# A change to a kernel

A Trainium2 kernel in Tile. Each change is traced through the code before it is run; then its result is given, and at the end why.

## The inputs

From the reference program:

~~~python
D_MODEL = 1024
BATCH = 1
SEQ = 256
DEPTH = 1
D_MIX = D_MODEL
HEAD_DIM = 64
NSA_HEADS = 8
NSA_KV_HEADS = 2
NSA_WIDTH = NSA_HEADS * HEAD_DIM
KV_W = NSA_KV_HEADS * HEAD_DIM
CONV_GROUPS = 8
CONV_WIDTH = D_MIX - NSA_WIDTH
CONV_K = 3
CMP_BLK = 32
CMP_STRIDE = 16
SEL_BLK = 64
SEL_TOPN = 8
WINDOW = 512
Q_BLK = 64
FORCE_SCORE = 1e4
REL_BUCKETS = 32
REL_MAX_DIST = 128
PEER_HEADS = 8
PEER_NKEYS = 128
PEER_EXPERTS = PEER_NKEYS * PEER_NKEYS
PEER_QDIM = 128
PEER_TOPK = 16
PEER_CHUNK = 128
EPS = 1e-6
IN_SIZES = (NSA_WIDTH, KV_W, KV_W, KV_W, KV_W, KV_W, KV_W, NSA_HEADS * 3,
            CONV_WIDTH, CONV_WIDTH, CONV_WIDTH)
IN_COLS = sum(IN_SIZES)
SPLIT_POINTS = tuple(int(v) for v in np.cumsum(IN_SIZES)[:-1])
kernel_name = 'hybrid_nsa_shortconv_peer'
_drawn_inputs = setup_inputs
def setup_inputs(seed: int = 0) -> dict:
    key = jax.random.key(seed)
    ks = jax.random.split(key, 24)
    L, D, dh = DEPTH, D_MODEL, HEAD_DIM
    def nrm(k, shape, s):
        return jax.random.normal(k, shape, jnp.float32) * s
    def gain(k, shape):
        return 1.0 + 0.05 * jax.random.normal(k, shape, jnp.float32)
    return {
        'x': nrm(ks[0], (BATCH, SEQ, D), 1.0),
        'c': nrm(ks[1], (BATCH, D), 1.0),
        'ln_mix_g': gain(ks[2], (L, D)),
        'ln_ffn_g': gain(ks[3], (L, D)),
        'w_mod': nrm(ks[4], (L, D, 6 * D), 0.5 * D ** -0.5),
        'b_mod': nrm(ks[5], (L, 6 * D), 0.02),
        'w_in': nrm(ks[6], (L, D, IN_COLS), D ** -0.5),
        'cmp_pe_k': nrm(ks[7], (L, CMP_BLK, dh), 0.1),
        'cmp_pe_v': nrm(ks[8], (L, CMP_BLK, dh), 0.1),
        'cmp_wk1': nrm(ks[9], (L, CMP_BLK * dh, dh), (CMP_BLK * dh) ** -0.5),
        'cmp_wk2': nrm(ks[10], (L, dh, dh), dh ** -0.5),
        'cmp_wv1': nrm(ks[11], (L, CMP_BLK * dh, dh), (CMP_BLK * dh) ** -0.5),
        'cmp_wv2': nrm(ks[12], (L, dh, dh), dh ** -0.5),
        'conv_w': nrm(ks[13], (L, CONV_K, 1, CONV_WIDTH), CONV_K ** -0.5),
        'norm_attn_g': gain(ks[14], (L, NSA_WIDTH)),
        'norm_conv_g': gain(ks[15], (L, CONV_WIDTH)),
        'w_out': nrm(ks[16], (L, D_MIX, D), D_MIX ** -0.5),
        'peer_wq': nrm(ks[17], (L, D, PEER_HEADS * PEER_QDIM), D ** -0.5),
        'peer_keys': nrm(ks[18], (L, PEER_HEADS, 2, PEER_NKEYS, PEER_QDIM // 2), (PEER_QDIM // 2) ** -0.5),
        'peer_u': nrm(ks[19], (L, PEER_EXPERTS, D), D ** -0.5),
        'peer_v': nrm(ks[20], (L, PEER_EXPERTS, D), PEER_HEADS ** -0.5),
        'rel_table': nrm(ks[21], (REL_BUCKETS, NSA_HEADS), 0.5),
        'ln_final_g': gain(ks[22], (D,)),
    }
def setup_inputs(seed=0):
    import zlib
    import numpy as np
    out = dict(_drawn_inputs(seed))
    spreads = {}
    factors = {'ln_ffn_g': 4.015,
     'cmp_pe_k': 8.0,
     'cmp_pe_v': 3.886,
     'norm_attn_g': 4.927,
     'norm_conv_g': 4.572}
    for name, (base, spread) in spreads.items():
        noise = np.random.default_rng([zlib.crc32(name.encode()), seed]).standard_normal(out[name].shape)
        drawn = base * np.exp(spread * noise) if base else spread * noise
        out[name] = __import__('jax').numpy.asarray(drawn.astype(out[name].dtype))
    for name, factor in factors.items():
        out[name] = (out[name] * factor).astype(out[name].dtype)
    return out
~~~

## The kernel

This version passes the check below. Parts that the changes do not touch are left out, as marked.

~~~python
import math
from contextlib import ExitStack
from itertools import chain, zip_longest
import numpy as np
import concourse.bass as bass
import concourse.tile as tile
from concourse import mybir
from concourse.masks import make_identity
F32 = mybir.dt.float32
F32R = mybir.dt.float32r
F16 = mybir.dt.float16
I32 = mybir.dt.int32
U32 = mybir.dt.uint32
AF = mybir.ActivationFunctionType
OP = mybir.AluOpType
AX = mybir.AxisListType.X
PSUM = bass.MemoryType.PSUM
DRAM = bass.MemoryType.DRAM
T = 256
D = 1024
KT_ = 8
INTER = (0, 4, 1, 5, 2, 6, 3, 7)
H = 8
NE = 128
XA = 28
XG = 62
XL = 92
NL = NE - 3
LISTS = ((0, 64, 36, 13, 48), (64, NL, 35, 12, 47))
XM = 100
# ... lines 31 to 44 left out
def layer(nc, tc, d, dbg=None):
    V, S, G, E, Q = nc.vector, nc.scalar, nc.gpsimd, nc.tensor, nc.sync
    es = ExitStack()
    def pool(name, bufs=1, space=None, stack=es, side=None):
        kw = {"space": space} if space is not None else {}
        if side:
            kw["side"] = side
        return stack.enter_context(tc.tile_pool(name=name, bufs=bufs, **kw))
    def show(name, ap):
        if dbg and name in dbg:
            Q.dma_start(dbg[name], ap)
    def mm(out, lhsT, rhs, start, stop):
        E.matmul(out, lhsT, rhs, start=start, stop=stop)
# ... lines 58 to 61 left out
    lists, room_v = {}, []
    def gather(out, rows, ix):
        G.indirect_dma_start(out=out, out_offset=None, in_=rows, in_offset=bass.IndirectOffsetOnAxis(ap=ix, axis=0))
    def weights(src, n=D):
        if isinstance(src, int):
            raw = room_v.pop(0)()
            gather(raw, vrows, lists["v"][:, src:src + 1])
        else:
            raw = wst.tile([128, n], F32, name="wraw", bufs=4)
            Q.dma_start(raw, src)
        return raw
    def mod_tile(j, k):
        return d["w_mod"][k * 128:(k + 1) * 128, j * D:(j + 1) * D]
    lanes = {}
    def in_order(ins):
        eng = ins.ins.engine
        if lanes is not None:
            if eng in lanes:
                lanes.pop(eng).close()
            lanes[eng] = ExitStack()
            lanes[eng].enter_context(tc.issue_after(ins.ins))
    def split(raw, name="w", p=wst, bufs=3, low=V):
        n = raw.shape[1]
        hi = p.tile([128, n], F32R, name=name + "hi", tag=name + "hi", bufs=bufs)
        lo = p.tile([128, n], F32R, name=name + "lo", bufs=bufs)
        if act_busy[0]:
            act_busy[0] -= 1
            V.tensor_copy(hi, raw)
        else:
            in_order(S.copy(hi, raw))
        in_order(low.tensor_sub(lo, raw, hi.bitcast(F32)))
# ... lines 93 to 95 left out
    def put(src, n=D, low=V, use=None, room=lambda: True):
        order.append((src, n, use or (lambda raw: ready.append(split(raw, low=low))), room))
    def put_out(k):
        put(d["w_out"][k], D, use=lambda raw: outs.append(split(raw, "wo", f, 5)), room=lambda: len(outs) < 5)
    def load():
        while order:
            src, n, use, room = order[0]
            col = isinstance(src, int) and taken.index(src) % 7 < 3
            if sum(c == col for *_, c in raws) >= (3 if col else RAW):
                break
            order.pop(0)
            raws.append((weights(src, n), use, room, col))
    def ahead(n=3):
        load()
        while raws and len(ready) < n and raws[0][2]():
            raw, use, *_ = raws.pop(0)
            use(raw)
            load()
    def next_weights():
        ahead()
        return ready.pop(0)
    for i in (4, 5, 0, 1, 2, 3):
        put(win[i])
    for k in range(0, KT_, 2):
        put(wv[:, k * 280:(k + 2) * 280], 560)
    for i in (6, 7):
        put(win[i])
    for c in range(4):
        for i in (16, 12, 8):
            put(win[i + c], low=G if (3 * c + (16 - i) // 4) % 2 else V)
        if c > 1:
            for k in (2 * c, 2 * c + 1):
                put_out(k)
    put_out(0)
    for k in range(1, 4):
        put(d["w_out"][k])
    for h in range(H):
# ... lines 133 to 140 stand in the diff
    for e0, _, n0, m0, m1 in LISTS:
        both, alone = list(range(e0 + m0, e0 + n0)), list(range(e0, e0 + m0)) + list(range(e0 + n0, e0 + m1))
        taken += both[:2] + [q for two in zip_longest(both[2:], alone) for q in two if q is not None]
    for q in taken:
        put(q)
    hs = ExitStack()
    hp_ = pool("hT", stack=hs, side="right")
# ... lines 148 to 155 left out
    xn = f.tile([128, 2, D], F32, name="x")
    for a in range(2):
        Q.dma_start(xn[:, a], d["x"][a * 128:(a + 1) * 128])
# ... lines 159 to 163 left out
    S.preload_act_table_set("natural_log_exp_and_others")
# ... lines 165 to 168 left out
    def rstd_steps(out, sums, n, name, rest=None, p=None):
        w = sums.shape[1]
        t = (p or aw).tile([128, 4, w], F32, name=name, bufs=1)
        V.tensor_scalar(t[:, 0], sums, 1.0 / n, EPS if rest is None else rest, op0=OP.mult, op1=OP.add)
        S.activation(t[:, 1], t[:, 0], AF.Ln)
        S.activation(t[:, 2], t[:, 1], AF.Exp, scale=-0.5)
# ... lines 175 to 185 left out
    def rstd(*args):
        for _ in rstd_steps(*args):
            pass
    cact = const.tile([128, KT_], F32, name="cact")
    ct = f.tile([128, KT_], F32, name="ct")
    S.activation(ct, vec[:, V_C:V_C + 8], AF.Exp, scale=-1.0)
    V.tensor_scalar(ct, ct, 1.0, None, op0=OP.add)
    V.reciprocal(ct, ct)
    V.tensor_mul(cact, vec[:, V_C:V_C + 8], ct)
    def gather_mod(acc, w, k):
        if k == 0:
            return V.tensor_scalar(acc, w, cact[:, 0:1], None, op0=OP.mult)
        else:
            return V.scalar_tensor_tensor(acc, w, cact[:, k:k + 1], acc, op0=OP.mult, op1=OP.add)
# ... lines 200 to 205 left out
    def mod_vec(j, acc, vb):
        o = const.tile([128, KT_], F32, name="mod%d" % j)
        V.tensor_add(o, mod_cols(acc, 0, KT_, "scc", 1), vec[:, vb:vb + KT_])
        return o
    def row_bias(row, out, queue=Q):
        queue.dma_start(out, bass.AP(tensor=d["rows"].tensor, offset=d["rows"].offset + row * D, ap=[[0, 128], [1, D]]))
    def mod_rows(acc, out, bias, psp, tag):
        for n in range(2):
            p = psp.tile([128, 512], F32, name=tag, bufs=2)
            mm(p, ones, acc[:, n * 512:(n + 1) * 512], True, True)
            V.tensor_add(out[:, n * 512:(n + 1) * 512], p, bias[:, n * 512:(n + 1) * 512])
    def macc():
        return f.tile([128, D], F32, name="macc", bufs=4)
    ms1 = f.tile([128, 2], F32, name="ms1")
    r1 = f.tile([128, 2], F32, name="r1")
# ... lines 221 to 223 left out
    rstd(r1, ms1, D, "rs1")
    xT = f.tile([128, KT_, T], F32, name="xT", tag="xT")
    for a in range(2):
        S.activation(xs[a], xn[:, a], AF.Copy, scale=r1[:, a:a + 1])
    for k in range(0, KT_, 2):
# ... lines 229 to 237 left out
    mm(p, rels.rearrange("p r h -> p (r h)"), oneh, True, True)
# ... lines 239 to 243 left out
    for k in range(KT_):
        gather_mod(acc, weights(mod_tile(1, k)), k)
    A1 = const.tile([128, KT_], F32, name="A1")
    sh1 = const.tile([128, KT_], F32, name="sh1")
    pA = mod_cols(acc, 0, KT_)
    acc = macc()
    for k in range(KT_ - 1):
        gather_mod(acc, weights(mod_tile(0, k)), k)
        if k == 4:
            V.tensor_add(A1, pA, vec[:, V_SC1:V_SC1 + KT_])
            V.scalar_tensor_tensor(A1, A1, 1.0, vec[:, V_G1:V_G1 + 8], op0=OP.add, op1=OP.mult)
    w = weights(mod_tile(0, KT_ - 1))
    for k0, k1 in ((0, 2), (2, KT_)):
        cs = slice(k0 * 128, k1 * 128)
        V.scalar_tensor_tensor(acc[:, cs], w[:, cs], cact[:, KT_ - 1:KT_], acc[:, cs], op0=OP.mult, op1=OP.add)
    ahead(1)
    hT = [hp_.tile([128, KT_, T], F32R, name=n) for n in ("hhi", "hlo")]
    for k0, k1 in ((0, 2), (2, KT_)):
        V.tensor_add(sh1[:, k0:k1], mod_cols(acc, k0, k1), vec[:, V_SH1 + k0:V_SH1 + k1])
        for k in range(k0, k1, 2):
            t = aw.tile([128, 2, T], F32, name="ht", tag="pts", bufs=2)
            for i in range(2):
                S.activation(hT[0][:, k + i], xT[:, k + i], AF.Identity, scale=A1[:, k + i:k + i + 1],
                             bias=sh1[:, k + i:k + i + 1])
            V.tensor_scalar(t[:, 0], xT[:, k], A1[:, k:k + 1], sh1[:, k:k + 1], op0=OP.mult, op1=OP.add)
            S.activation(t[:, 1], xT[:, k + 1], AF.Identity, scale=A1[:, k + 1:k + 2], bias=sh1[:, k + 1:k + 2])
            for i in range(2):
                V.tensor_sub(hT[1][:, k + i], t[:, i], hT[0][:, k + i].bitcast(F32))
    def prod3(out, whi, wlo, k_w, k_h, first, last, n=T, off=0):
        hh, hl = hT[0][:, k_h, off:off + n], hT[1][:, k_h, off:off + n]
        mm(out, whi[:, k_w * 128:(k_w + 1) * 128], hh, first, False)
        mm(out, whi[:, k_w * 128:(k_w + 1) * 128], hl, False, False)
        mm(out, wlo[:, k_w * 128:(k_w + 1) * 128], hh, False, last)
    accs = {j: macc() for j in (2, 3, 4)}
    def side_mods():
        tiles = [(j, k) for j in (2, 3, 4) for k in range(KT_)]
        def load(n):
            if n < len(tiles):
                w = f.tile([128, D], F32, name="mraw", bufs=2)
                Q.dma_start(w, mod_tile(*tiles[n]))
                loaded.append(w)
# ... lines 285 to 288 left out
        for n, (j, k) in enumerate(tiles):
            if n:
                load(n + 1)
            w = loaded.pop(0)
            if n < 8 or k == 0:
                in_order(gather_mod(accs[j], w, k))
            else:
                in_order(S.activation(w, w, AF.Copy, scale=cact[:, k:k + 1]))
                G.tensor_add(accs[j], accs[j], w)
# ... lines 298 to 300 left out
    def more_side(n):
        while nside[0] < n:
            next(side, None)
            nside[0] += 1
    def project():
        whi, wlo = next_weights()
        p = ps.tile([128, T], F32, name="pj", bufs=2)
        for k in range(KT_):
            prod3(p, whi, wlo, k, k, k == 0, k == KT_ - 1)
# ... lines 310 to 318 left out
    for s in range(2):
        Y = f.tile([128, 4, 144], F32, name="Y%d" % s)
        G.memset(Y, 0.0)
        p = project()
        Q.dma_start(Y[:, 2, 0:16], d["pe"][:, s])
# ... lines 324 to 327 left out
        Ys.append(Y)
        if s == 0:
            for i in range(2):
                Q.dma_start(cw1[i], d["cw1"][:, i])
            Q.dma_start(cw2, d["cw2"])
    def compress(s):
        hp = ps.tile([64, 3, 16], F32, name="pt", bufs=2)
        for j in range(16):
            ya = Ys[s][:, 0:3, j:j + 128].rearrange("p g (n e) -> p g n e", e=8)[:, :, :, 0]
            mm(hp, cw1[s][:, j, :], ya, j == 0, j == 15)
# ... lines 338 to 346 left out
        S.activation(t[:, 2], t[:, 1], AF.Exp, scale=-2.0 * math.sqrt(2.0 / math.pi))
# ... lines 348 to 350 left out
        G.memset(hid, 0.0)
# ... lines 352 to 371 left out
    def keys(b):
# ... lines 373 to 377 left out
        for _ in zip_longest(*gens):
# ... lines 379 to 410 left out
    V.tensor_scalar(gate, gate, 1.0, None, op0=OP.add)
    V.reciprocal(gate, gate)
    rowi = f.tile([128, 1], F32, name="rowi")
    G.iota(rowi, pattern=[[0, 1]], base=0, channel_multiplier=1, allow_small_or_imprecise_dtypes=True)
    V.tensor_scalar(rowi, rowi, 31.0, None, op0=OP.is_ge)
# ... lines 416 to 423 left out
    class Unit:
# ... lines 425 to 428 left out
        def scores(self, g):
# ... lines 430 to 439 left out
            self.heads.append((sc, aw.tile([128, 2, T], F32, name="Sb", bufs=3)))
# ... lines 441 to 509 left out
    def out_products(p, m, w, a, cs, ks):
        ts = slice(a * 128, (a + 1) * 128)
        for k in ks:
            mm(p, m[0][:, k, ts], w[k][0][:, cs], k == 0, False)
            mm(p, m[0][:, k, ts], w[k][1][:, cs], False, False)
            mm(p, m[1][:, k, ts], w[k][0][:, cs], False, k == 3)
    gt1 = macc()
    def add_out(p, r, a, cs):
        t = aw.tile([128, 512], F32, name="cot", bufs=2)
        t = t[:, :cs.stop - cs.start]
        V.scalar_tensor_tensor(t, p, r[:, a:a + 1], gt1[:, cs], op0=OP.mult, op1=OP.mult)
        V.tensor_add(xn[:, a, cs], xn[:, a, cs], t)
    def conv():
        bias = aw.tile([128, D], F32, name="mbias", tag="junk", bufs=1)
# ... lines 524 to 529 left out
        for c in range(4):
# ... lines 531 to 548 left out
            S.activation(mc[0][:, c], oc, AF.Copy, scale=gc)
# ... lines 550 to 558 left out
            if c == 3:
# ... lines 560 to 562 left out
                for a in range(2):
                    mm(p[:, a:a + 1], sums[:, a * 128:(a + 1) * 128], ones[:, 0:1], True, True)
# ... lines 565 to 567 left out
        for a in range(2):
            for n in range(2):
                cs = slice(n * 512, n * 512 + 512)
                p = ps.tile([128, 512], F32, name="pj", bufs=2)
                out_products(p, mc, outs, a, cs, range(4))
                yield
                add_out(p, rc, a, cs)
# ... lines 575 to 579 left out
    next(fill)
    for u, unit in enumerate(units):
        after = units[u + 1] if u + 1 < len(units) else None
        before = units[u - 1] if u else None
# ... lines 584 to 595 left out
        next(fill, None)
# ... lines 597 to 599 left out
        next(fill, None)
# ... lines 601 to 604 left out
        next(fill, None)
# ... lines 606 to 608 left out
        next(fill, None)
# ... lines 610 to 612 left out
    for _ in fill:
        pass
# ... lines 615 to 619 left out
    w = outs[4:] + [ready.pop(0) for _ in range(3)]
    parts = [(ps.tile([128, 512], F32, name="sc" if a else "pj", bufs=2), a, slice(n * 512, n * 512 + 512))
             for a in range(2) for n in range(2)]
    def part(i, ks):
        p, a, cs = parts[i]
        out_products(p, ma, w, a, cs, ks)
    ms2 = f.tile([128, 2, 8], F32, name="ms2")
    def attn_out(i, at, c0=0, c1=512):
        p, a, cs = parts[i]
        cs = slice(cs.start + c0, cs.start + c1)
        t = aw.tile([128, 512], F32, name="cot", bufs=2)[:, :c1 - c0]
        V.scalar_tensor_tensor(t, p[:, c0:c1], ra[:, a:a + 1], gt1[:, cs], op0=OP.mult, op1=OP.mult)
        yield
        V.tensor_add(xn[:, a, cs], xn[:, a, cs], t)
        yield
        j = aw.tile([128, 512], F32, name="j2", tag="junk", bufs=1)
        S.activation(j[:, :c1 - c0], xn[:, a, cs], AF.Square, accum_out=ms2[:, a, at:at + 1])
        yield
    def gather_squares(a, i):
        V.tensor_scalar(ms2[:, a, 4 + i:5 + i], ms2[:, a, i:i + 1], 1.0 / D, ms2[:, a, 3 + i:4 + i] if i else EPS,
                        op0=OP.mult, op1=OP.add)
    def diagonal(a, i, out):
        yield from rstd_steps(ms2[:, a, 7:8], ms2[:, a, i:i + 1], D, "rs2%d" % a, ms2[:, a, 3 + i:4 + i])
        V.tensor_scalar(out, ident, ms2[:, a, 7:8], None, op0=OP.mult)
    def norm_turned(a, dg):
        out = {}
        n = 2 if a else 4
        for j in range(0, 4, n):
            for i in (0, 4):
                p = ps.tile([128, n, 128], F32, name=("sc" if i else "pj") if a else "pt", bufs=2)
                for k in range(n):
                    mm(p[:, k], xn[:, a, (i + j + k) * 128:(i + j + k + 1) * 128], dg, True, True)
                    out[i + j + k] = p[:, k]
        return out
    def modulate2(a, pts):
        ts = slice(a * 128, (a + 1) * 128)
        t = macc().rearrange("p (k n) -> p k n", k=KT_)
# ... lines 657 to 661 left out
        for k in range(4):
# ... lines 663 to 665 left out
            S.activation(t[:, k + 4], pts[k + 4], AF.Identity, scale=A2[:, k + 4:k + 5], bias=sh2[:, k + 4:k + 5])
# ... lines 667 to 670 left out
    last = units[-1]
    part(0, range(3))
    part(1, range(1))
    last.turn_out(oT)
    part(1, range(1, 3))
    last.split_out(oT)
    ra = f.tile([128, 2], F32, name="ra")
    t = f.tile([128, 2], F32, name="sqt")
    V.tensor_reduce(t, sqa, axis=AX, op=OP.add)
    r = rstd_steps(ra, t, 512, "rat")
    next(r)
    last.split_out_low(oT)
    for _ in r:
        pass
# ... lines 685 to 691 left out
    next(p1)
    next(p1)
    gather_squares(0, 0)
    run(p1)
    next(p2)
    next(d0)
    next(p2)
# ... lines 699 to 703 left out
    x1d = dram.tile([128, 2, D], F32, name="x1d")
# ... lines 705 to 709 left out
    next(d1)
    next(mod0)
    run(d1)
    next(mod0)
    next(mod0)
    mod1 = modulate2(1, norm_turned(1, dg[1]))
    next(mod1)
    run(mod0, mod1)
    show("x1", xn)
    fs.close()
    sl = ExitStack()
    gp = pool("gidx")
    io1 = gp.tile([128, 128], F16, name="io1")
    lp = pool("lists")
    bt = ExitStack()
    Ba = pool("Ba", stack=bt).tile([128, XA, T], F32, name="Ba")
    us = ExitStack()
# ... lines 727 to 733 stand in the diff
    kps = pool("pstk", space=PSUM, stack=kb)
    pk = k.tile([128, H, 128], F32, name="pk")
    for hh in (slice(0, 2), slice(2, H)):
        Q.dma_start(pk[:, hh], d["pk"][:, hh])
    ahead()
    iof = k.tile([128, 128], F32, name="iof")
    G.iota(iof, pattern=[[1, 128]], base=0, channel_multiplier=0, allow_small_or_imprecise_dtypes=True)
    V.tensor_copy(io1, iof)
    keys = k.tile([128, 4, T, 2], F16, name="keys")
    io50 = k.tile([128, 50], F32, name="io50")
    S.dma_start(io50, bass.AP(tensor=d["perm"].tensor, offset=d["perm"].offset, ap=[[0, 128], [1, 50]]))
    sco = k.tile([128, 2, H, 2, 128], F32, name="sco")
    def queries():
        def score(q, h):
            p = [kps.tile([128, 2, 128], F32, name="pk", bufs=2) for s in range(2)]
            for a in range(2):
                for s in range(2):
                    half = slice(s * 64, (s + 1) * 64)
                    mm(p[s][:, a], q[half, a * 128:(a + 1) * 128], pk[half, h], True, True)
# ... lines 753 to 755 left out
        for h in range(H):
            whi, wlo = next_weights()
            p = kps.tile([128, T], F32, name="pq", bufs=2) if h else bank.tile([128, T], F32, name="oT")
            for kk in INTER:
                prod3(p, whi, wlo, kk, kk, kk == 0, kk == KT_ - 1)
# ... lines 761 to 767 left out
    def topk():
        v = k.tile([128, 16, 2, 16], F32, name="tv")
        ix = k.tile([128, 16, 2, 16], U32, name="tix")
        lo8, hi8 = slice(0, 8), slice(8, 16)
        def top16(v, ix, srcs, n):
            ms = [k.tile([128, n], F32, name="tm%d_%d" % (n, i), bufs=2) for i in range(len(srcs))]
            every = list(zip(v, ix, srcs, ms))
            for vv, _, s, _ in every:
                V.max(vv[:, lo8], s)
            for vv, ii, s, _ in every:
                V.max_index(ii[:, lo8], vv[:, lo8], s)
            yield
            for vv, _, s, m in every:
                V.match_replace(m, vv[:, lo8], s, -3.0e38)
            for vv, _, _, m in every:
                V.max(vv[:, hi8], m)
            yield
            for vv, ii, _, m in every:
                V.max_index(ii[:, hi8], vv[:, hi8], m)
            yield
        for th in (a * 8 + h for h in range(H) for a in range(2)):
            for _ in top16([v[:, th, s] for s in range(2)], [ix[:, th, s] for s in range(2)],
# ... lines 790 to 811 left out
        for th in range(0, 16, 2):
            two = range(th, th + 2)
            for _ in top16([tv[:, i] for i in two], [tp[:, i] for i in two], [cand[:, i] for i in two], 50):
# ... lines 815 to 825 left out
        tpf = kps.tile([128, 16, 16], F32, name="tpf", tag="pk", bufs=2)
        V.tensor_copy(tpf, tp)
        yield 0.00
        cid = k.tile([128, 16, 50], F32, name="cid")
        at = 0
        for a0, a1, b0, b1 in (p for g in PAIRS for p in g):
            na, nb = a1 - a0, b1 - b0
            V.tensor_tensor(cid[:, :, at:at + na * nb].rearrange("p t (a b) -> p t a b", b=nb),
                            ixf[:, :, 0, a0:a1].unsqueeze(3).to_broadcast([128, 16, na, nb]),
# ... lines 835 to 843 stand in the diff
            for g, pairs in enumerate(PAIRS):
                w_ += sum((a1 - a0) * (b1 - b0) for a0, a1, b0, b1 in pairs)
                sh, ts, rs = [128, 8, 4, w_], slice(a * 8, a * 8 + 8), slice(g * 4, g * 4 + 4)
                e = k.tile([128, 8, 4, 50], F32, name="eq", bufs=2)[:, :, :, :w_]
                V.tensor_tensor(e, tpf[:, ts, rs].unsqueeze(3).to_broadcast(sh),
                                io50[:, :w_].unsqueeze(1).unsqueeze(1).to_broadcast(sh), op=OP.is_equal)
                V.tensor_tensor(e, e, cidp[a][:, :, :w_].unsqueeze(2).to_broadcast(sh), op=OP.mult)
                V.tensor_reduce(eid[:, ts, rs], e, axis=AX, op=OP.add)
# ... lines 852 to 865 stand in the diff
        yield 9.0
    def u_tile(i):
        whi, wlo = next_weights()
        n = len(psums)
        p = psums[i % n][:, i // n % 2]
        for kk in range(KT_):
# ... lines 872 to 882 stand in the diff
    for r in rows:
# ... lines 884 to 889 stand in the diff
        if h > 1:
            next(steps)
            next(steps)
            next(steps)
# ... lines 894 to 899 stand in the diff
    for _ in steps:
# ... lines 901 to 906 stand in the diff
        for a in range(2):
            ts = slice(a * 128, (a + 1) * 128)
            E.transpose(keyT[n // 2][:, n % 2, ts], keys[:, n, ts].rearrange("p t b -> p (t b)").bitcast(F32), ident)
    tk.close()
    def doubled(ap):
        return ap.bitcast(F16).rearrange("p (n b) -> p n b", b=2)
    Bb = pool("Bb", stack=bt).tile([128, NE - XA, T], F32, name="Bb")
    B = ((Ba, 0, XA), (Bb, XA, NE))
    def parts(e0, e1):
        return [(t[:, max(e0, a) - a:min(e1, b) - a], max(e0, a)) for t, a, b in B if max(e0, a) < min(e1, b)]
    def paired(out, a, n, b, op):
        m = out.shape[2] // 2
        sh = [128, n, m, 2]
        a = a.rearrange("p (m b) -> p m b", b=2).unsqueeze(1).to_broadcast(sh) if len(a.shape) == 2 else \
            a.rearrange("p n (m b) -> p n m b", b=2)
        V.tensor_tensor(out.rearrange("p n (m b) -> p n m b", b=2), a,
                        doubled(b).unsqueeze(2).to_broadcast(sh), op=op)
# ... lines 924 to 926 left out
    class Gate:
        tb, placed, act = 0, 0, XA
        hot, sums = [], []
        def onehots(self):
            if self.tb == T // 8:
                return
            ts = slice(self.tb * 8, self.tb * 8 + 8)
            o = []
            for s, name in ((1, "o2"), (0, "o1")):
                o.append(oh.tile([128, 8, 128], F16, name=name, bufs=1 + s))
                paired(o[-1], io1, 8, keyT[0][:, s, ts], OP.is_equal)
            gw = []
            for s in range(2):
                gw.append(oh.tile([128, 8, 128], F16, name="gw%d" % s, bufs=2))
                paired(gw[-1], o[1], 8, keyT[1][:, s, ts], OP.mult)
            self.hot.append((self.tb, o[0], gw))
            self.tb += 1
        def products(self):
            tb, o2, gw = self.hot.pop(0)
            for a in range(2):
                p = gps.tile([128, 4, 128], F32, name="pg", bufs=4)
                for b in range(4):
                    mm(p[:, b], o2[:, a * 4 + b], gw[0][:, a * 4 + b], True, False)
                    mm(p[:, b], o2[:, a * 4 + b], gw[1][:, a * 4 + b], False, True)
                self.sums.append((tb * 8 + a * 4, p))
        def place(self):
            while self.sums:
                t, p = self.sums.pop(0)
                S.copy(Bb[:, self.act - XA:, t:t + 4], p[:, :, self.act:].rearrange("p t e -> p e t"))
                for b, e in parts(0, self.act):
                    b = b[:, :, t:t + 4]
                    V.tensor_tensor(b, p[:, :, e:e + b.shape[1]].rearrange("p t e -> p e t"), b, op=OP.mult)
                self.placed = t + 4
    gate = Gate()
    gate.onehots()
# ... lines 962 to 968 stand in the diff
            S.activation(b[:, n:], p[:, n:], AF.Gelu_apprx_tanh)
        if n:
            S.activation(p[:, :n], p[:, :n], AF.Gelu_apprx_tanh)
            owed.append((b[:, :n], p[:, :n]))
        gate.act = i + 1
    def settle():
        while owed:
            b, p = owed.pop(0)
            V.tensor_tensor(b, p, b, op=OP.mult)
    for i in range(XA, XG):
        gelu_tile(i)
        for _ in range((T // 8 * (i + 1 - XA) + XG - XA - 1) // (XG - XA) - (gate.tb - len(gate.hot))):
# ... lines 981 to 990 left out
    lw = pool("listwork", stack=ls)
    lps = pool("pslist", space=PSUM, side="right", stack=ls)
    used = lp.tile([128, 2, NE], F32, name="used")
    lists["act"] = lp.tile([128, NL], I32, name="ixact")
    lists["v"] = lp.tile([128, NL], I32, name="ixv")
    place = lp.tile([128, 2, NE, 2], F16, name="place")
    paired_ = [place[:, n].rearrange("p e b -> p (e b)").bitcast(F32) for n in range(2)]
    miss = lp.tile([1, 2, 4], F32, name="miss")
    missi = lp.tile([1, 1], I32, name="missi")
    e2 = lp.tile([128, 1], F32, name="e2")
    G.iota(e2, pattern=[[0, 1]], base=0, channel_multiplier=1, allow_small_or_imprecise_dtypes=True)
    e1p = lp.tile([128, 128, 2], F16, name="e1p")
    V.tensor_scalar(e1p, io1.unsqueeze(2).to_broadcast([128, 128, 2]), 1.0, None, op0=OP.add)
    e1p = e1p.rearrange("p e b -> p (e b)").bitcast(F32)
    one16 = lp.tile([128, 128], F16, name="one16")
    V.memset(one16, 1.0)
    tri = lp.tile([128, 128], F16, name="tri")
    V.tensor_scalar(tri, io1, e2, None, op0=OP.is_gt)
    same = lp.tile([128, 2, 128], F16, name="same")
    for n, t in enumerate((one16, tri)):
        V.memset(same[:, n], 0.0)
        for e0, e, *_ in LISTS:
            V.tensor_copy(same[e0:e, n, e0:e], t[e0:e, e0:e])
    def find_used(e0, e1):
        for b, e in parts(e0, e1):
# ... lines 1016 to 1039 stand in the diff
        V.scalar_tensor_tensor(t, p[:, 0], 128.0, t, op0=OP.mult, op1=OP.add)
        for name, less in (("act", 128.0 * e0), ("v", 128.0)):
            V.tensor_scalar(lists[name][:, q0:q0 + n], t, -less, 0.0, op0=OP.add, op1=OP.max)
    ready_lists = []
    def make_list():
        e1s = lw.tile([128, 128, 2], F16, name="e1s")
        V.tensor_scalar(e1s.rearrange("p e b -> p (e b)"), one16[:, 0:1].to_broadcast([128, 256]), e2, 1.0,
                        op0=OP.mult, op1=OP.add)
        e1c = keyT[1][:, 0, :128]
        for e in range(0, NE, 8):
# ... lines 1050 to 1052 left out
        f = lw.tile([128, 2, NL], F16, name="f")
        V.tensor_scalar(f, used[:, :, :NL], 0.0, None, op0=OP.is_gt)
        m = lw.tile([128, 3, NL], F16, name="m")
        V.tensor_tensor(m[:, 1], f[:, 0], f[:, 1], op=OP.mult)
        V.tensor_tensor(m[:, 0], f[:, 0], m[:, 1], op=OP.subtract)
        V.tensor_tensor(m[:, 2], f[:, 1], m[:, 1], op=OP.subtract)
        V.memset(place, 255.0)
        yield 4.0
# ... lines 1061 to 1067 stand in the diff
        pos, ends = (x.rearrange("p (c e) -> p c e", c=3) for x in (pos_[:, :3 * NL], pos_[:, 3 * NL:]))
        for c in range(3):
            mm(pos[:, c], tri, m[:, c], True, False)
            for b in range(c):
                mm(pos[:, c], cs[:, b], same[:NL, 0, :NL], False, False)
            mm(pos[:, c], cs[:, c], same[:NL, 1, :NL], False, True)
# ... lines 1074 to 1089 stand in the diff
        for n in range(2):
            V.tensor_copy(place[:, n, :NL], pi[:, 1 + n].unsqueeze(2).to_broadcast([128, NL, 2]))
        yield 6.0
        pt = keyT[0][:, 0].rearrange("p (n e) -> p n e", n=2)
        for n in range(2):
            E.transpose(pt[:, n], paired_[n], ident)
        psb = lw.tile([128, 2, 128], F32, name="placeTs")
        S.copy(psb, pt)
        for n, (_, _, n0, m0, m1) in enumerate(LISTS):
            V.tensor_scalar(miss[:, n, 0:1], ends[0:1, 1, n:n + 1], n0 * 128.0, None, op0=OP.is_gt)
# ... lines 1100 to 1104 left out
        plp = keyT[0][:, 1].rearrange("p (n e) -> p n e", n=2)
        for n in range(2):
            E.transpose(plp[:, n], psb[:, n], ident)
        yield 3.0
        for e0, e, _, _, n in LISTS:
            n += n % 2
            p = lps.tile([128, 2, n], F32, name="numbers%d" % e0, tag="sums")
            yield from list_part(p, lw, (plp[:, 0], plp[:, 1]), e1c, e0, e, e0, n)
            yield 3.0
            row_numbers(p, e0, e0, lw, n)
            yield 1.2
# ... lines 1116 to 1127 stand in the diff
            for b, e0 in parts(max(stored[0], l0), min(e, l1)):
                at = (1 + e0 - l0) * 128
                Q.dma_start(r[at:at + b.shape[1] * 128].rearrange("(e p) t -> p e t", p=128), b)
        stored[0] = e
    def columns_of(e, count=1):
        (b, _), = parts(e, e + 4 * count)
        b = b.rearrange("p e t -> p (e t)")
        return b.rearrange("p (a n) -> p a n", n=D) if count > 1 else b
    picked = {}
    def list_of(q):
        return int(q >= LISTS[1][0])
    g2 = columns_of(0)
    held = list(range(8, 56)) + list(range(60, 104)) + list(range(120, 124))
    x1, lnf, y = columns_of(108, 2), columns_of(116), columns_of(8, 2)
    held_v = [columns_of(4), columns_of(56), columns_of(104)]
    def wst_raw():
        return wst.tile([128, D], F32, name="wraw", bufs=4)
    def column(t):
        return lambda: t
    room_v += [column(held_v[n % 7]) if n % 7 < 3 else wst_raw for n in range(len(taken))]
    def pick():
        q = later.pop(0)
        (t, _), = parts(held[0], held[0] + 1)
        held.pop(0)
        gather(t[:, 0], rows[list_of(q)], lists["act"][:, q:q + 1])
        picked[q] = t[:, 0]
    later = list(taken)
    work = make_list()
    credit[0] = 0.0
    log = []
    for i in range(XG, NE):
        gelu_tile(i)
        if len(owed) > 1:
            b, p = owed.pop(0)
            V.tensor_tensor(b, p, b, op=OP.mult)
        if i == XM - 4:
# ... lines 1164 to 1175 stand in the diff
            for _ in range(1 + (i % 3 == 0)):
                if len(picked) < NA and held[0] < stored[0] - 2:
                    log.append(i)
                    pick()
    print("picks from", log[:1], "picked", len(picked), "stored", stored[0], "lists", ready_lists)
    assert len(ready_lists) == 2
    for _ in work:
        pass
    settle()
    store_rows(NL)
    ls.close()
    hs.close()
    us.close()
    vp = pool("picked", side="right")
    vps = pool("psout", space=PSUM, side="right")
    acc = [[vps.tile([128, 512], F32, name="acc%d%d" % (a, n)) for n in range(2)] for a in range(2)]
    begun = [False, False]
    def split_acts(src, cs):
        ah = vp.tile([128, T], F32R, name="ah", bufs=4)
        al = vp.tile([128, T], F32R, name="al", bufs=4)
        S.copy(ah[:, cs], src[:, cs])
        V.tensor_sub(al[:, cs], src[:, cs], ah[:, cs].bitcast(F32))
        return ah, al
    def out_tile(acts, w, a, ns=(0, 1), stop=False):
        (ah, al), (vh, vl) = acts, w
        ts = slice(a * 128, (a + 1) * 128)
        for j, (l, r) in enumerate(((ah, vh), (ah, vl), (al, vh))):
            for n in ns:
                mm(acc[a][n], l[:, ts], r[:, n * 512:(n + 1) * 512], j == 0 and not begun[a], stop and j == 2)
        begun[a] = True
    def columns(halves):
        return slice(128 * halves[0], 128 * halves[-1] + 128)
# ... lines 1208 to 1215 stand in the diff
    n0 = len(picked)
# ... lines 1217 to 1230 stand in the diff
        else:
            for a in halves:
                out_tile(acts, w, a, stop=n == ends_at[a])
    for n in range(2):
        for acts, w in last:
            out_tile(acts, w, 1, (n,), acts is last[-1][0])
    def rest_of_list():
        with ExitStack() as rest:
# ... lines 1239 to 1242 left out
            for n, (e0, e, _, _, q0) in enumerate(LISTS):
                q0 = min(q0 + q0 % 2, e - e0)
                n = e - e0 - q0
                p = xps.tile([128, 2, n + n % 2], F32, name="xnumbers%d" % e0)
                for _ in list_part(p, xp, paired_, e1p, e0, e, e0 + q0, n + n % 2):
                    pass
                row_numbers(p[:, :, :n], e0, e0 + q0, xp, n)
            begun[:] = [False, False]
            for q in range(NL):
                halves = [a for a in range(2) if a not in halves_of(q)]
                if halves:
                    raw = wst.tile([128, D], F32, name="wraw", bufs=4)
                    gather(raw, vrows, lists["v"][:, q:q + 1])
                    w = split(raw)
                    t = vp.tile([128, T], F32, name="picked", bufs=6)
                    gather(t, rows[list_of(q)], lists["act"][:, q:q + 1])
                    acts = split_acts(t, columns(halves))
                    for a in halves:
                        out_tile(acts, w, a, stop=q == NL - 1)
# ... lines 1262 to 1264 left out
    def residual(fin, a, n, c0=0, c1=512):
        cs = slice(n * 512 + c0, n * 512 + c1)
        t = fin.tile([128, c1 - c0], F32, name="ft%d" % c0)
        V.tensor_mul(t, acc[a][n][:, c0:c1], g2[:, cs])
        yield
        V.tensor_add(x1[:, a, cs], x1[:, a, cs], t)
        yield
    def squares(ms, a, i, c0, c1, out):
        S.activation(out[:, :c1 - c0], x1[:, a, c0:c1], AF.Square, accum_out=ms[:, a, i:i + 1])
    def mean(ms, a, i):
        V.tensor_scalar(ms[:, a, 4 + i:5 + i], ms[:, a, i:i + 1], 1.0 / D, ms[:, a, 3 + i:4 + i] if i else EPS,
                        op0=OP.mult, op1=OP.add)
    def norm(fin, ms, a, i):
        return rstd_steps(ms[:, a, 7:8], ms[:, a, i:i + 1], D, "rs3%d" % a, ms[:, a, 3 + i:4 + i], fin)
    def store(a, eng, c0, c1):
        eng.dma_start(d["out"][a * 128:(a + 1) * 128, c0:c1], y[:, a, c0:c1])
    def tail(fin):
# ... lines 1282 to 1298 stand in the diff
        next(nrm)
        next(rb)
        next(nrm)
        next(ra)
        squares(ms, 1, 1, 512, 768, junk)
# ... lines 1304 to 1323 stand in the diff
    bt.close()
    es.close()
def _onehot():
    dist = 255 - np.arange(384)
    n = np.maximum(dist, 0)
    ratio = np.log(np.maximum(n, 1).astype(np.float32) / np.float32(16)) / np.float32(math.log(128 / 16))
    large = 16 + (ratio.astype(np.float32) * np.float32(16)).astype(np.int32)
# ... lines 1331 to 1344 left out
def _layout(x, c, ln_mix_g, ln_ffn_g, w_mod, b_mod, w_in, cmp_pe_k, cmp_pe_v, cmp_wk1, cmp_wk2, cmp_wv1, cmp_wv2,
# ... lines 1346 to 1364 left out
    return {k: ac(v) for k, v in {
# ... lines 1366 to 1369 left out
        "pk": np.asarray(peer_keys)[0].transpose(1, 3, 0, 2).reshape(128, 8, 128),
# ... lines 1371 to 1373 left out
def kernel(**inputs):
    import concourse.bacc as _bacc
    from concourse.bass_utils import run_bass_kernel_spmd as _run
# ... lines 1377 to 1381 left out
    d["out"] = nc.dram_tensor("out", (T, D), F32, kind="ExternalOutput").ap()
# ... lines 1383 to 1385 left out
    return r.results[0]["out"].reshape(1, T, D)
~~~

## The check

Each version is built for the chip and then run in the instruction-level simulator with its race detector on. The run must end, and the outputs must be finite and agree with the reference within bounds. A version can fail by a data race, a semaphore race, a deadlock, NaN or inf, wrong values, a read of memory that it has not written, or a refusal by the build. The simulator fills memory that was never written with NaN and refuses most reads of bytes that still belong to an earlier tile. Tile gives a tile its slot at its first write; tiles of one tag take their slots in the order in which the code first writes them, while other ready work may be reordered; a deadlock over slots is found when the kernel is built.

## Change 1, to the kernel above

~~~diff
--- before.py
+++ after.py
@@ -133,8 +133,6 @@
         put(d["wq"][h], low=G if h < 3 else V)
     for i in range(NE):
         put(d["ut"][i], low=G if i < XL else V)
-        if i < 3 * KT_ and i % 3 == 2:
-            put(mod_tile(5, i // 3), D, use=lambda raw: last_gate(raw))
     for i in range(NL, NE):
         put(d["v"][i])
     taken = []
@@ -727,7 +725,6 @@
     ps = pool("psg", space=PSUM, stack=us)
     psums = [ps.tile([128, 2, T], F32, name="ps%d" % n) for n in range(2)]
     acc5d = dram.tile([128, D], F32, name="acc5d")
-    nmod = [0]
     tk = ExitStack()
     k = pool("topk", stack=tk)
     kb = ExitStack()
@@ -835,9 +832,10 @@
                             ixf[:, :, 1, b0:b1].unsqueeze(2).to_broadcast([128, 16, na, nb]), op=OP.add)
             at += na * nb
         cidp = [kps.tile([128, 8, 50], F32, name="cid%d" % a, tag="pq", bufs=2) for a in range(2)]
+        yield 2.60
         for a in range(2):
             S.copy(cidp[a], cid[:, a * 8:a * 8 + 8])
-        yield 2.60
+        yield 0.50
         eid = k.tile([128, 16, 16], F32, name="eid")
         for a in range(2):
             w_ = 0
@@ -852,14 +850,15 @@
                 yield 0.3 + 0.08 * w_
         show("eid", eid)
         show("w16", w)
-        ei = k.tile([128, 3, T], I32, name="ei")
-        V.tensor_copy(ei[:, 0], eid.rearrange("p t j -> p (t j)"))
-        V.tensor_scalar(ei[:, 1], ei[:, 0], 7, None, op0=OP.logical_shift_right)
-        V.tensor_scalar(ei[:, 2], ei[:, 0], 127, None, op0=OP.bitwise_and)
+        ei0 = kps.tile([128, T], I32, name="ei0", tag="pk", bufs=2)
+        ei = kps.tile([128, 2, T], I32, name="ei", tag="pq", bufs=2)
+        V.tensor_copy(ei0, eid.rearrange("p t j -> p (t j)"))
+        V.tensor_scalar(ei[:, 0], ei0, 7, None, op0=OP.logical_shift_right)
+        V.tensor_scalar(ei[:, 1], ei0, 127, None, op0=OP.bitwise_and)
         two = lambda ap: ap.unsqueeze(2).to_broadcast([128, T, 2])
         for n in range(2):
-            V.tensor_copy(keys[:, n], two(ei[:, 1 + n]))
-        ws = k.tile([128, T], F32, name="ws")
+            V.tensor_copy(keys[:, n], two(ei[:, n]))
+        ws = kps.tile([128, T], F32, name="ws", tag="pk", bufs=2)
         V.tensor_scalar(ws, w.rearrange("p t j -> p (t j)"), GSC, None, op0=OP.mult)
         V.tensor_copy(keys[:, 2], two(ws))
         V.tensor_tensor(keys[:, 3], two(ws), keys[:, 2], op=OP.subtract)
@@ -872,11 +871,17 @@
             prod3(p, whi, wlo, kk, kk, kk == 0, kk == KT_ - 1)
         return p
     acc5 = k.tile([128, D], F32, name="acc5")
-    def last_gate(raw):
-        gather_mod(acc5, raw, nmod[0])
-        nmod[0] += 1
-        if nmod[0] == KT_:
-            Q.dma_start(acc5d, acc5)
+    raw5 = []
+    def last_gate(i):
+        n, r = divmod(i + 5, 3)
+        if r == 0 and n - 1 < KT_:
+            raw5.append(k.tile([128, D], F32, name="raw5", bufs=2))
+            Q.dma_start(raw5[-1], mod_tile(5, n - 1))
+        n, r = divmod(i, 3)
+        if r == 0 and 0 < n <= KT_:
+            gather_mod(acc5, raw5[n - 1], n - 1)
+            if n == KT_:
+                Q.dma_start(acc5d, acc5)
     rows = [dram.tile([(1 + e - e0) * 128, T], F32, name="rows%d" % e0) for e0, e, *_ in LISTS]
     zero = lp.tile([128, T], F32, name="zero")
     G.memset(zero, 0.0)
@@ -884,6 +889,7 @@
         S.dma_start(r[0:128], zero)
     credit = [0.0]
     steps = topk()
+    last_gate(-2)
     for h, _ in enumerate(queries()):
         if h == H:
             S.activation(Ba[:, 0], u_tile(0), AF.Gelu_apprx_tanh)
@@ -894,6 +900,7 @@
     show("sco", sco)
     for i in range(1, XA):
         S.activation(Ba[:, i], u_tile(i), AF.Gelu_apprx_tanh)
+        last_gate(i)
         credit[0] += FREE
         while credit[0] > 0:
             credit[0] -= next(steps, 9.0)
@@ -901,6 +908,7 @@
         pass
     kb.close()
     bs.close()
+    first = u_tile(XA)
     kt = pool("pskey", space=PSUM, stack=us)
     keyT = [kt.tile([128, 2, T], F32, name="keyT%d" % n) for n in range(2)]
     for n in range(4):
@@ -962,7 +970,7 @@
     gate.onehots()
     owed = []
     def gelu_tile(i):
-        p = u_tile(i)
+        p = first if i == XA else u_tile(i)
         gate.place()
         n, b = gate.placed, Bb[:, i - XA]
         if n < T:
@@ -1016,24 +1024,27 @@
             V.tensor_reduce(used[:, :, e:e + b.shape[1]].rearrange("p a e -> p e a"),
                             b.rearrange("p e (a t) -> p e a t", a=2), axis=AX, op=OP.max, apply_absolute_value=True)
     def list_part(p, work, pl, e1, e0, e, q0, n):
-        last = None
-        for c0 in list(range(e0, e, 8)) + [None]:
-            if c0 is not None:
+        starts, chunks = list(range(e0, e, 8)), []
+        for n_ in range(len(starts) + 2):
+            if n_ < len(starts):
+                c0 = starts[n_]
                 w = min(8, e - c0)
                 cs = slice(c0, c0 + w)
-                r = work.tile([128, 8, 128], F16, name="oneR", bufs=2)
+                r = work.tile([128, 8, 128], F16, name="oneR", bufs=3)
                 paired(r[:, :w], io1, w, pl[0][:, cs], OP.is_equal)
-                q = work.tile([128, 8, n], F16, name="oneQ%d" % n, tag="oneQ", bufs=1)
+                q = work.tile([128, 8, n], F16, name="oneQ%d" % n, tag="oneQ", bufs=2)
                 paired(q[:, :w], io1[:, q0:q0 + n], w, pl[1][:, cs], OP.is_equal)
-                t = work.tile([128, 8, 2, n], F16, name="oneT%d" % n, tag="oneT", bufs=2)
+                t = work.tile([128, 8, 2, n], F16, name="oneT%d" % n, tag="oneT", bufs=3)
+                paired(t[:, :w, 0], q[:, :w], w, e1[:, cs], OP.mult)
+                chunks.append((c0, w, r, q, t))
+            if 0 <= n_ - 1 < len(starts):
+                _, w, _, q, t = chunks[n_ - 1]
                 S.activation(t[:, :w, 1], q[:, :w], AF.Copy, scale=e2)
-                paired(t[:, :w, 0], q[:, :w], w, e1[:, cs], OP.mult)
-                yield 1.7
-            if last:
-                l0, lw_, r0, t0 = last
-                for c in range(lw_):
-                    mm(p, r0[:, c], t0[:, c].rearrange("p k q -> p (k q)"), l0 + c == e0, l0 + c == e - 1)
-            last = c0 is not None and (c0, w, r, t)
+            if n_ >= 2:
+                l0, w, r, _, t = chunks[n_ - 2]
+                for c in range(w):
+                    mm(p, r[:, c], t[:, c].rearrange("p k q -> p (k q)"), l0 + c == e0, l0 + c == e - 1)
+            yield 1.5
     def row_numbers(p, e0, q0, work, n):
         t = work.tile([128, n], F32, name="rowf%d" % n, tag="rowf")
         V.tensor_copy(t, p[:, 1])
@@ -1061,7 +1072,7 @@
         sums = lps.tile([128, 3, 128], F32, name="sums")[:NL]
         for c in range(3):
             mm(sums[:, c], m[:, c], one16, True, True)
-        cs = lw.tile([NL, 3, 128], F16, name="cs")
+        cs = lw.tile([NL, 3, 128], F16, name="cs", tag="oneR", bufs=3)
         V.tensor_copy(cs, sums)
         yield 4.0
         pos_ = lps.tile([128, 3 * NL + 6], F32, name="pos")
@@ -1074,16 +1085,16 @@
         for c in range(3):
             for b in range(c + 1):
                 mm(ends[:, c], cs[:, b], same[:NL, 0, 0:NL:LISTS[1][0]], b == 0, b == c)
-        t = lw.tile([128, 3, NL], F32, name="t3", tag="t3")
+        t = lw.tile([128, 3, NL], F32, name="t3", tag="oneR", bufs=3)
         V.tensor_tensor(t, pos, m, op=OP.mult)
-        un = lw.tile([128, NL], F32, name="un")
+        un = lw.tile([128, NL], F32, name="un", tag="oneR", bufs=3)
         V.tensor_tensor(un, f[:, 0], m[:, 2], op=OP.add)
         V.tensor_scalar(un, un, -16384.0, 16384.0, op0=OP.mult, op1=OP.add)
         for c in range(3):
             V.tensor_tensor(un, un, t[:, c], op=OP.add)
         e0 = LISTS[1][0]
         V.tensor_scalar(un[:, e0:], un[:, e0:], 128.0 * e0, None, op0=OP.add)
-        pi = lw.tile([128, 3, NL], I32, name="pi", tag="t3")
+        pi = lw.tile([128, 3, NL], I32, name="pi", tag="oneR", bufs=3)
         V.tensor_copy(pi[:, 0], un)
         V.tensor_scalar(pi[:, 1], pi[:, 0], 127, None, op0=OP.bitwise_and)
         V.tensor_scalar(pi[:, 2], pi[:, 0], 7, None, op0=OP.logical_shift_right)
@@ -1116,12 +1127,15 @@
             ready_lists.append(e0)
     stored = [0]
     def gate_rows(acc5, out):
+        yield
         V.tensor_scalar(out, out, 1.0 / GSC, None, op0=OP.mult)
         V.tensor_scalar(acc5, acc5, 1.0 / GSC, None, op0=OP.mult)
-        for n in range(2):
-            cs = slice(n * 512, n * 512 + 512)
-            p = keyT[n].rearrange("p a t -> p (a t)")
+        yield
+        parts_ = [(keyT[n].rearrange("p a t -> p (a t)"), slice(n * 512, n * 512 + 512)) for n in range(2)]
+        for p, cs in parts_:
             mm(p, ones, acc5[:, cs], True, True)
+        yield
+        for p, cs in parts_:
             V.tensor_add(out[:, cs], p, out[:, cs])
     def store_rows(e):
         for r, (l0, l1, *_) in zip(rows, LISTS):
@@ -1164,12 +1178,14 @@
             acc5 = columns_of(4)
             Q.dma_start(acc5, acc5d)
             row_bias(1, g2)
-        if i == XM:
-            gate_rows(acc5, g2)
+            gated = gate_rows(acc5, g2)
+            next(gated)
+        if i >= XM:
+            next(gated, None)
         if i % 2 == 0 or i > NE - 4:
             due = min(NL, i - 2, 8 * (i - XG) // 3 if i < 92 else 78 + 4 * (i - 90) // 3)
             store_rows(max(stored[0], due))
-        credit[0] += 2.7
+        credit[0] += 2.5 if i + 3 < XL else 1.3
         while credit[0] > 0:
             credit[0] -= next(work, 9.0)
         if ready_lists and stored[0] >= LISTS[1][0]:
@@ -1208,8 +1224,16 @@
     def halves_of(q):
         e0, _, n0, m0, m1 = LISTS[list_of(q)]
         return [a for a, (q0, q1) in enumerate(((0, n0), (m0, m1))) if q0 <= q - e0 < q1]
+    sources = [(Bb[:, i - XA], [0, 1]) for i in range(NL, NE)] + [(q, halves_of(q)) for q in taken]
+    split_ahead = []
+    def next_acts():
+        while sources and len(split_ahead) < 3:
+            t, halves = sources.pop(0)
+            split_ahead.append((split_acts(picked.pop(t) if isinstance(t, int) else t, columns(halves)), halves))
+        return split_ahead.pop(0)
+    S.preload_act_table_set("natural_log_exp_and_others")
     for i in range(NL, NE):
-        acts = split_acts(Bb[:, i - XA], slice(0, T))
+        acts, _ = next_acts()
         w = next_weights()
         for a in range(2):
             out_tile(acts, w, a)
@@ -1217,14 +1241,12 @@
     ends_at = {a: max(n for n, q in enumerate(taken) if a in halves_of(q)) for a in range(2)}
     last = []
     for n, q in enumerate(taken):
-        while later and len(taken) - len(later) < n0 + 2 + (n + 1) * 6 // 10:
+        while later and len(taken) - len(later) < n0 + 4 + (n + 1) * 6 // 10:
             pick()
         if n == 40:
             Q.dma_start(x1, x1d)
             row_bias(2, lnf)
-            S.preload_act_table_set("natural_log_exp_and_others")
-        t, halves = picked.pop(q), halves_of(q)
-        acts = split_acts(t, columns(halves))
+        acts, halves = next_acts()
         w = next_weights()
         if n >= len(taken) - 3:
             last.append((acts, w))
@@ -1282,17 +1304,14 @@
         ms = fin.tile([128, 2, 8], F32, name="ms")
         run(residual(fin, 0, 0))
         squares(ms, 0, 0, 0, 512, junk)
-        G.tensor_mul(y[:, 0, :512], x1[:, 0, :512], lnf[:, :512])
         run(residual(fin, 0, 1))
         squares(ms, 0, 1, 512, 1024, junk)
-        G.tensor_mul(y[:, 0, 512:], x1[:, 0, 512:], lnf[:, 512:])
         mean(ms, 0, 0)
         res, nrm = residual(fin, 1, 0), norm(fin, ms, 0, 1)
         next(res)
         next(nrm)
         next(res)
         squares(ms, 1, 0, 0, 512, junk)
-        G.tensor_mul(y[:, 1, :512], x1[:, 1, :512], lnf[:, :512])
         ra, rb = residual(fin, 1, 1, 0, 256), residual(fin, 1, 1, 256, 512)
         next(nrm)
         next(ra)
@@ -1304,20 +1323,19 @@
         mean(ms, 1, 0)
         next(rb)
         squares(ms, 1, 2, 768, 1024, junk)
+        V.tensor_mul(y[:, 1, :512], x1[:, 1, :512], lnf[:, :512])
         r0, r1 = ms[:, 0, 7:8], ms[:, 1, 7:8]
-        V.tensor_scalar(y[:, 0, :512], y[:, 0, :512], r0, None, op0=OP.mult)
-        store(0, Q, 0, 512)
         mean(ms, 1, 1)
         nrm = norm(fin, ms, 1, 2)
         next(nrm)
-        S.activation(y[:, 0, 512:], y[:, 0, 512:], AF.Copy, scale=r0)
-        store(0, Q, 512, 1024)
-        V.tensor_mul(y[:, 1, 512:], x1[:, 1, 512:], lnf[:, 512:])
+        next(nrm)
+        V.scalar_tensor_tensor(y[:, 0], x1[:, 0], r0, lnf, op0=OP.mult, op1=OP.mult)
+        store(0, Q, 0, 1024)
         run(nrm)
-        S.activation(y[:, 1, :384], y[:, 1, :384], AF.Copy, scale=r1)
-        store(1, Q, 0, 384)
-        V.tensor_scalar(y[:, 1, 384:], y[:, 1, 384:], r1, None, op0=OP.mult)
-        store(1, S, 384, 1024)
+        S.activation(y[:, 1, :512], y[:, 1, :512], AF.Copy, scale=r1)
+        store(1, Q, 0, 512)
+        V.scalar_tensor_tensor(y[:, 1, 512:], x1[:, 1, 512:], r1, lnf[:, 512:], op0=OP.mult, op1=OP.mult)
+        store(1, S, 512, 1024)
     with ExitStack() as ts:
         tail(pool("fin", stack=ts))
     rest_of_list()
~~~

### Trace

**Step 1. Hunks in order.**
- The `mod_tile(5, ·)` puts and `nmod` go.
- In `topk`, the `cidp` copies move past a yield. `ei0`, `ei` and `ws` move to PSUM pool `kps` (tags pk, pq).
- `last_gate(i)` loads its own `raw5` tiles (2 x 4 KiB in `k`).
- `first = u_tile(XA)` runs before `keyT` is filled.
- `list_part` becomes three stages, with oneR 3, oneQ 2 and oneT 3 slots. `cs`, `t3`, `un` and `pi` share oneR.
- `gate_rows` becomes a generator on `keyT`.
- `credit` per tile drops from 2.7 to 2.5, then 1.3.
- The table preload moves earlier and the tail is rearranged.

**Step 2. `kps` tiles.** `ei0` and `ws` are 1024 bytes and `ei` is 2048, so each fits one bank. Tag pk is written in the order `tpf`, `ei0`, `ws`. `ws` needs the slot of `tpf`, last read in the `eid` loop before it. `ei` needs `cidp[0]`, also finished there. All writes to `ei0`, `ei` and `ws` are 4-byte and by VectorE, and `keys[:, 3]` has one PSUM tensor input. Legal. The yield between `cid` and the copies changes no data.

**Step 3. `last_gate` by hand.** i=-2: i+5=3, so n=1 and tile 0 loads. i=1: tile 1 loads. i=3: tile 0 is gathered and, with k=0, initialises `acc5`. i=4: tile 2 takes slot 0, free after i=3. i=19: tile 7 loads. i=24: n=8, k=7 is gathered and `acc5d` stored. The loop ends at 27, so all eight terms are included. The `k` pool closes before the 100 KiB `Bb` opens, so its net growth of about 4 KiB is off the likely peak.

**Step 4. `first`.** Tile 28 goes to `psums[0][:, 0]`, whose previous user was tile 24. `gelu_tile(28)` takes it and 29 follows, so weight order is kept.

**Step 5. `list_part` slots.** Trip 0 builds chunk 0. Trip 1 builds chunk 1 and ScalarE fills `t[:, :w, 1]` of chunk 0. Trip 2 multiplies chunk 0. In trip 3, r and t reuse chunk 0's slots, read in trip 2. In trip 2, q reuses chunk 0's slot, read in trip 1. The second list has starts 64..120 with a last w of 5; start holds at 64 and stop at 124. Before it, `pi` takes the slot of `cs`, whose last matmul is the `ends` one already issued. The slots hold.

**Step 6. Space in `lw`.** Old: 4096+768+3072+768+1500+500 = 10704 bytes. New: 6144+1536+4608 = 12288. Visible residents are: `wst` 40960, `hT` 16384, B 131072, `gp` 256, lists about 5650. Adding about 15300 for `lw` gives about 209620 of about 212,800. Constants are partly left out, and about 3.1 KiB remains for them. The printed ones (vectors, a 512-byte identity, ones) look smaller than that, so the space probably fits.

**Step 7. Can `gate_rows` overwrite live `keyT`?** `make_list` keeps `plp` in `keyT[0][:, 1]` and `e1c` in `keyT[1][:, 0, :128]`. Both are read by `list_part` until the second list's last chunk is built. The generator starts at i=96, scales at 100, and `mm(p, ones, acc5[:, cs], True, True)` overwrites both banks at i=101, ahead of that trip's work.

Credit by the end of i=100: 27 trips (62..88) at 2.5 are 67.5, and 12 trips at 1.3 are 15.6, together 83.1. Before the segment building the last chunk of list two, the printed costs are 4+4+6+3 = 17, list one 10·1.5+3+1.2 = 19.2, and seven trips 10.5: 46.7. To these come sixteen `find_used` segments of hidden cost x. The last read precedes the overwrite only if 46.7+16x < 83.1, so x < 2.275.

In the old code the overwrite was at i=100, after 38·2.7 = 102.6, against 17+17.8+11.9 = 46.7 plus 16x. That allowed x up to about 3.5. The margin has shrunk sharply.

**Step 8. What can x be?** Lines 1050 to 1052 are left out. Each `find_used` reduces 8·256 = 2048 fp32 elements. The Trainium skill's VectorE page says `tensor_reduce` runs only at 1x at 0.96 GHz, so the data alone takes 2.13 µs and fixed costs raise it to about 2.2 or more. If yields follow time, x is about 2.2 to 2.4, straddling the bound. Any yield in the hidden lines 1100 to 1104 would worsen it. Tile orders the accesses as written, so there would be no race: later chunks would compare against gate sums, match nothing, and yield wrong row numbers. The result would be finite and wrong.

**Step 9. Assertion on two lists.** Total credit is 67.5+39·1.3 = 118.2 against 55.4+16x. This holds up to x = 3.9.

**Step 10. Picks.** `taken` has 48+47 = 95 entries. In the v loop `next_acts` pops `taken[0]` and `taken[1]`, so `n0` is two smaller and the `+4` restores the old total. At n=92 entry 94 must be picked: original picks + 2 + 55 ≥ 95, so 38, where 36 sufficed. `NA` is left out. From about i=93 there is time for some 47 picks, so only `NA` could limit this.

**Step 11. `ah`/`al` with four slots.** Entry n+2 is split at call n into the slot of n-2, whose products are issued. `last` holds 92, 93 and 94 and nothing is allocated after them in the loop. No cycle.

**Step 12. Tail and preload.** `r0` is read where it was before. Row 1's first half is multiplied by `lnf` before ScalarE scales it by `r1` after `run(nrm)`. The second half and row 0 use one three-operand instruction over SBUF. Stores cover 0..1024 and 0..512, 512..1024. No Gelu follows the earlier preload, and Copy is filler in every set by the ScalarE page.

**Step 13. Weighing.** Everything printed closes except the shared `keyT` banks. `gate_rows` at i=101 meets a slowed `make_list` whose last read lies within a few tenths of a unit per step of the bound. The 2.13 µs floor on the reduction makes an overlap slightly more likely than not. The unseen yield and `NA` keep this uncertain. The forecast leans to wrong values through overwritten `plp` and `e1c`.

Verdict before the run: it gives wrong values (chance of passing: 46 in 100).

### Result

The version produced NaN or inf.

~~~text
NonfiniteError: keyT0_3755 has 8192 nan elements, 6.25%
~~~

## Trying a fix

Step 7 found it. In `keyT0_3755`, 8192 of 131072 is one half-word of sixteen per partition: the `oneR` comparison, 128·8·64·2 elements, reads overwritten `plp`. Place values repeat in both halves; gate sums need not. The repair must order `gate_rows` after both lists.

~~~diff
--- before.py
+++ after.py
@@ -1181,5 +1181,5 @@
             gated = gate_rows(acc5, g2)
             next(gated)
-        if i >= XM:
+        if i >= XM and len(ready_lists) == 2:
             next(gated, None)
         if i % 2 == 0 or i > NE - 4:
~~~

Both lists are past their last `keyT` read once `ready_lists` holds two. The new risk is finishing `gate_rows` before a gather reuses `columns_of(4)`, likely near i=124. The 38 picks needed put list one at i=99 or earlier; list two's 19.2 units at 1.3 end by about 115, so the sums end near 118. A fault hidden in the later tail remains possible. Chance of passing: 80 in 100.

The patched version passed the check.

The run, in which the patched version passed and which was not on a chip, bears out the overlap. The patch cures the fault: no sum is written to `keyT` until its last list read. It gives up the early fixed start of the sums. The i=124 for the reuse of `columns_of(4)` rests on left-out lines. Also worth mending: nothing checks that `gated` is exhausted before that reuse.

## Why change 1 failed

The rule comes from the code: where a tile is reused by hand, the program's own order decides what a later read gets, and Tile keeps that order. Before the change nothing tied `gate_rows` to `make_list` either; the credit of 2.7 per trip merely finished the reads before i=100. A chip would therefore also build wrong row numbers (not run).

The trace in hindsight. Steps 7 and 13 reached the cause. Step 8 gave the wrong outcome: "The result would be finite and wrong." It assumed that a finite fp32 value stays finite as read. The printed `return ap.bitcast(F16).rearrange("p (n b) -> p n b", b=2)` shows two halves, and a half with all exponent bits set and a nonzero mantissa is NaN. That made NaN possible. Step 13's forecast of wrong values rested on the same assumption.

The recount of step 7 holds: 27·2.5 + 12·1.3 = 83.1, and 17 + 19.2 + 10.5 = 46.7. Its bound of 2.275 concerns the last chunk, whose w is 5. A read of the reported size needs w=8, so a chunk at 112 or earlier was also unbuilt, which gives x of at least (83.1 − 45.2)/16 = 2.37 if no hidden yield adds to it.

Step 12 is loose about `r0`: its first read moves later, past two steps of row 1's norm, which does no harm. The trace named no second fault, and the patched version showed none. Step 9's assertion held, as the failing version was built and stopped at a data read.

To carry over. When a change moves the reads or the overwrite of a tile that is reused by hand, as by slowing a credit-driven generator, check that the overwrite still comes after the last read of the old values. Then follow the reader's dtype: fp32 data read through an F16 bitcast can be NaN although every fp32 value is finite.
